# A change to a kernel

A Trainium2 kernel in Tile. Each change is traced through the code before it is run; then its result is given, and at the end why.

## The inputs

From the reference program:

~~~python
D_MODEL = 2048
BATCH = 1
SEQ = 256
DEPTH = 1
HEAD_DIM = 128
N_HEADS_DIFF = 6
N_HEADS_MOBA = 4
N_HEADS_DIL = 6
N_SELF_HEADS = N_HEADS_DIFF + N_HEADS_MOBA + N_HEADS_DIL
W_DIFF = N_HEADS_DIFF * HEAD_DIM
W_MOBA = N_HEADS_MOBA * HEAD_DIM
W_DIL = N_HEADS_DIL * HEAD_DIM
MIX_WIDTH = W_DIFF + W_MOBA + W_DIL
DIFF_QK_DIM = HEAD_DIM // 2
Q_BLOCK = 128
MOBA_BLOCK = 256
MOBA_TOPK = 3
MOBA_Q_CHUNK = 64
DIL_PAIRS = ((128, 1), (512, 4), (2048, 16))
DIL_BLOCK = 128
N_BUCKETS = 32
REL_MAX_DIST = 2048
N_MEM = 256
N_MEM_HEADS = 4
MEM_WIDTH = N_MEM_HEADS * HEAD_DIM
D_FF = 5632
CONV_WIDTH = 3
NORM_EPS = 1e-6
NEG_INF = -1e30
kernel_name = 'hybrid_diff_moba_dilated_trunk'
_drawn_inputs = setup_inputs
def setup_inputs(seed: int = 0) -> dict:
    key = jax.random.key(seed)
    ks = jax.random.split(key, 19)
    f32 = jnp.float32
    def w(k, shape, fan_in):
        return jax.random.normal(k, shape, f32) * fan_in ** -0.5
    def gain(k, shape):
        return 1.0 + 0.02 * jax.random.normal(k, shape, f32)
    return {
        'x': jax.random.normal(ks[0], (BATCH, SEQ, D_MODEL), f32),
        'mem': jax.random.normal(ks[1], (BATCH, N_MEM, D_MODEL), f32),
        'w_in': w(ks[2], (DEPTH, D_MODEL, 3 * MIX_WIDTH), D_MODEL),
        'w_out': w(ks[3], (DEPTH, MIX_WIDTH, D_MODEL), MIX_WIDTH),
        'g_mix': gain(ks[4], (DEPTH, D_MODEL)),
        'diff_lambda': 0.1 * jax.random.normal(ks[5], (DEPTH, 4, DIFF_QK_DIM), f32),
        'diff_subln': gain(ks[6], (DEPTH, HEAD_DIM)),
        'rel_bias_table': 0.3 * jax.random.normal(ks[7], (N_BUCKETS, N_SELF_HEADS), f32),
        'g_cross': gain(ks[8], (DEPTH, D_MODEL)),
        'g_mem': gain(ks[9], (DEPTH, D_MODEL)),
        'w_cq': w(ks[10], (DEPTH, D_MODEL, MEM_WIDTH), D_MODEL),
        'w_ckv': w(ks[11], (DEPTH, D_MODEL, 2 * MEM_WIDTH), D_MODEL),
        'w_co': w(ks[12], (DEPTH, MEM_WIDTH, D_MODEL), MEM_WIDTH),
        'g_ffn': gain(ks[13], (DEPTH, D_MODEL)),
        'w_up': w(ks[14], (DEPTH, D_MODEL, 2 * D_FF), D_MODEL),
        'conv_w': w(ks[15], (DEPTH, CONV_WIDTH, D_FF), CONV_WIDTH),
        'conv_b': 0.01 * jax.random.normal(ks[16], (DEPTH, D_FF), f32),
        'w_down': w(ks[17], (DEPTH, D_FF, D_MODEL), D_FF),
        'g_final': gain(ks[18], (D_MODEL,)),
    }
def setup_inputs(seed=0):
    import zlib
    import numpy as np
    out = dict(_drawn_inputs(seed))
    spreads = {}
    factors = {'g_mix': 3.32,
     'diff_subln': 5.417,
     'g_cross': 8.0,
     'g_mem': 8.0,
     'g_ffn': 4.043,
     'conv_b': 28.277,
     'g_final': 8.083}
    for name, (base, spread) in spreads.items():
        noise = np.random.default_rng([zlib.crc32(name.encode()), seed]).standard_normal(out[name].shape)
        drawn = base * np.exp(spread * noise) if base else spread * noise
        out[name] = __import__('jax').numpy.asarray(drawn.astype(out[name].dtype))
    for name, factor in factors.items():
        out[name] = (out[name] * factor).astype(out[name].dtype)
    return out
~~~

## The kernel

This version passes the check below. Parts that the changes do not touch are left out, as marked.

~~~python
import math
from contextlib import ExitStack
import numpy as np
import concourse.bass as bass
import concourse.tile as tile
from concourse import mybir
from concourse.masks import make_identity
from concourse._compat import with_exitstack
F32 = mybir.dt.float32
F32R = mybir.dt.float32r
AF = mybir.ActivationFunctionType
ALU = mybir.AluOpType
AX = mybir.AxisListType
P = 128
D = 2048
S = 256
NT = 2
KD = D // P
HA, HB, HC = 6, 4, 6
NH = HA + HB + HC
DFF = 5632
KF = DFF // P
CW = 3
NMH = 4
MW = NMH * P
NBUCK = 32
EPS = 1e-6
NEG = -1.0e30
LAM_INIT = 0.8 - 0.6 * math.exp(-0.3 * 0)
HALF = 1024
NRAW = 3
# ... lines 32 to 34 left out
MIX, MEM, CROSS, FFN = range(4)
BUCKET_AT = list(range(17)) + [22, 30, 40, 54, 73, 99, 134, 182, 246]
RL = 384
def bias_constants():
# ... lines 39 to 42 left out
    add = np.full((NH, RL), NEG, np.float32)
# ... lines 44 to 49 left out
def trunk(ctx, tc, x, mem, w_in, w_out, g_mix, diff_lambda, diff_subln, rel_bias_table, g_cross, g_mem,
          w_cq, w_ckv, w_co, g_ffn, w_up, conv_w, conv_b, w_down, g_final, onehot, biasadd, out):
    nc = tc.nc
    PE, DVE, ACT, POOL, SP = nc.tensor, nc.vector, nc.scalar, nc.gpsimd, nc.sync
    PSUM = bass.MemoryType.PSUM
    cst = ctx.enter_context(tc.tile_pool(name="cst", bufs=1))
    wpool = ctx.enter_context(tc.tile_pool(name="wpool", bufs=1))
    tmp = ctx.enter_context(tc.tile_pool(name="tmp", bufs=1))
    buf0 = ctx.enter_context(tc.tile_pool(name="buf0", bufs=1))
# ... lines 59 to 61 left out
    buf1 = att_ctx.enter_context(tc.tile_pool(name="buf1", bufs=1))
    head_ctx = ExitStack()
    pools = {"att": head_ctx.enter_context(tc.tile_pool(name="heads", bufs=1)), "nqk": 16, "nv": 2}
    ctx.enter_context(tc.manual_schedule())
    def acc_tile():
        return psum.tile([P, 512], F32, tag="acc", name="acc", bufs=NACC)
    def at_tile():
        return psum.tile([P, 512], F32, tag="at", name="at", bufs=8 - NACC)
    turn = [0]
    def any_tile():
        turn[0] += 1
        return (acc_tile if turn[0] % 8 < NACC else at_tile)()
# ... lines 74 to 81 stand in the diff
    def wsrc(w, row0, nk, col0, ncol):
        pitch = w.shape[-1]
        return bass.AP(tensor=w.tensor, offset=w.offset + row0 * pitch + col0,
                       ap=[[pitch, P], [P * pitch, nk], [1, ncol]])
    def load(p, parts=1):
        p.raw = wpool.tile([P, 2 * HALF], F32, tag="raw", name="raw", bufs=NRAW)
        at = 0
        for src in p.srcs:
            n = 1
            for _, c in src.ap[1:]:
                n *= c
            dst = p.raw[:, at:at + n]
            if len(src.ap) == 3:
                dst = dst.rearrange("p (k n) -> p k n", k=src.ap[1][1])
            if parts == 1:
                SP.dma_start(dst, src)
            else:
                m = src.ap[1][1] // 2
                for h in range(2):
                    half = bass.AP(tensor=src.tensor, offset=src.offset + h * m * src.ap[1][0],
                                   ap=[list(src.ap[0]), [src.ap[1][0], m], list(src.ap[2])])
# ... lines 103 to 118 stand in the diff
    POOL.memset(mhalf, -0.5)
    gT = cst.tile([P, 4, KD], F32, name="gT")
    def rstd_of(ss, n, width, r=None):
        ms = small(width, f"ms{width}")
        DVE.tensor_scalar(ms, ss, 1.0 / n, EPS, op0=ALU.mult, op1=ALU.add)
        if r is None:
# ... lines 125 to 159 stand in the diff
        def mm(pi):
            def f(p, h):
                hi, lo = (a.rearrange("p (k n) -> p k n", k=2) for a in p.parts[h])
                for n in range(4):
                    if pi == 0 and h == 0:
                        accs[n] = bank()
                    for j in range(2):
                        k = 4 * pi + 2 * h + j
                        xk = src()[:, k, :]
                        PE.matmul(accs[n], hi[:, j, n * P:(n + 1) * P], xk, start=(k == 0), stop=False)
                        PE.matmul(accs[n][:, :S], lo[:, j, n * P:(n + 1) * P], xk[:, :S], start=False,
                                  stop=(k == rows - 1))
                    if pi == rows // 4 - 1 and h == 1:
                        evac(n, accs[n])
            return f
        for pi in range(rows // 4):
            pieces.append(Piece([wsrc(w, pi * 512, 4, col0, 512)], mm(pi)))
    def astat_chunk(w, col0, ncol, src, evac, korder):
# ... lines 178 to 180 left out
        last = len(korder) // nk - 1
        def mm(pi):
            def f(p, h):
                hi, lo = (a.rearrange("p (k n) -> p k n", k=nkh) for a in p.parts[h])
                for t in range(NT):
                    if pi == 0 and h == 0:
                        accs[t] = acc_tile()
                    o = accs[t][:, :ncol]
                    for j in range(nkh):
                        i = nk * pi + nkh * h + j
                        k = korder[i]
                        xh = src()[:, k, t * P:(t + 1) * P]
                        xl = src()[:, k, S + t * P:S + (t + 1) * P]
                        PE.matmul(o, xh, hi[:, j, :], start=(i == 0), stop=False)
                        PE.matmul(o, xh, lo[:, j, :], start=False, stop=False)
                        PE.matmul(o, xl, hi[:, j, :], start=False, stop=(i == len(korder) - 1))
                    if pi == last and h == 1:
                        evac(t, o)
            return f
        for pi in range(last + 1):
            ks = korder[pi * nk:(pi + 1) * nk]
            srcs, at = [], 0
            while at < nk:
# ... lines 204 to 206 left out
                srcs.append(wsrc(w, ks[at] * P, n, col0, ncol))
                at += n
            pieces.append(Piece(srcs, mm(pi)))
    def merge(a):
        t = tmp.tile([P, S], F32, tag="mg", name="mg", bufs=4)
# ... lines 212 to 376 stand in the diff
            ncol = min(512, nheads * P - done)
            key = (tag, done // 512)
            def evac(t, o, key=key, ncol=ncol):
                if t == 0:
                    vN[key] = pools["att"].tile([P, NT, 512], F32, tag="v", name="v", bufs=pools["nv"])
# ... lines 382 to 391 stand in the diff
    group(C0, HC, HA + HB, "C", P ** -0.5)
# ... lines 393 to 413 stand in the diff
        def evac(t, o):
            xc = xbig[:, t, c * 512:(c + 1) * 512]
            DVE.tensor_tensor(xc, o, xc, op=ALU.add)
            square_sum(xc, ss[:, 4 * t + c:4 * t + c + 1])
        return evac
    korder = list(range(HA)) + list(range(HA + HB, NH)) + list(range(HA, HA + HB))
    astat_chunk(w_out, 0, 512, lambda: mixed["t"], add_out(0, ss1), korder)
    memdone = now()
    for c in range(1, 4):
        astat_chunk(w_out, c * 512, 512, lambda: mixed["t"], add_out(c, ss1), korder)
    ssm = small(8, "ssm", 1)
    memx = {}
    def load_mem(i):
# ... lines 427 to 539 stand in the diff
        o = outs[t, 2 * h + n]
        wh, wl = hi[:, n * 512:(n + 1) * 512], lo[:, n * 512:(n + 1) * 512]
        PE.matmul(o, ah, wh, start=(k == 0), stop=False)
        PE.matmul(o, ah, wl, start=False, stop=False)
        PE.matmul(o, al, wh, start=False, stop=(k == KF - 1))
    ss3 = small(8, "ss3", 1)
    fin = {}
    def down(k):
        def f(p, h):
            if k == 0 and h == 0:
                for t in range(NT):
                    for n in range(4):
                        outs[t, n] = any_tile()
            fin[k] = p
            if k < KF - TAIL:
                for t in range(NT):
                    for n in range(2):
                        down_mm(p, k, h, t, n)
            elif k == KF - 1 and h == 1:
                for t in range(NT):
                    for n in range(4):
                        for kk in range(KF - TAIL, KF):
                            down_mm(fin[kk], kk, n // 2, t, n % 2)
                        xc = xbig[:, t, n * 512:(n + 1) * 512]
                        DVE.tensor_tensor(xc, outs[t, n], xc, op=ALU.add)
                        square_sum(xc, ss3[:, 4 * t + n:4 * t + n + 1])
                        DVE.tensor_tensor(xc, xc, gfin["t"][:, n * 512:(n + 1) * 512], op=ALU.mult)
                    tot = small(1, "tot3", 2)
                    DVE.reduce_sum(tot, ss3[:, 4 * t:4 * t + 4], axis=AX.X)
                    r = rstd_of(tot, D, 1)
                    for n in range(4):
                        xc = xbig[:, t, n * 512:(n + 1) * 512]
                        if n % 2:
                            ACT.activation(xc, xc, AF.Copy, scale=r)
                        else:
                            DVE.tensor_scalar_mul(xc, xc, r)
                        SP.dma_start(out[t * P:(t + 1) * P, n * 512:(n + 1) * 512], xc)
# ... lines 577 to 588 stand in the diff
    nload = 0
    xv = x.rearrange("(t p) d -> p t d", p=P)
    for c in range(4):
        SP.dma_start(xbig[:, :, c * 512:(c + 1) * 512], xv[:, :, c * 512:(c + 1) * 512])
        if nload < NRAW:
            load(pieces[nload], 1 if nload else 2)
            nload += 1
    table = cst.tile([NBUCK, NH], F32, name="table")
    POOL.dma_start(table, rel_bias_table)
    oh = pools["att"].tile([P, RL], F32, tag="s", name="s", bufs=4)[:NBUCK]
    POOL.dma_start(oh, onehot)
    badd = pools["att"].tile([P, RL], F32, tag="s", name="s", bufs=4)[:NH]
    POOL.dma_start(badd, biasadd)
    lp = pools["att"].tile([P, S], F32, tag="on", name="on", bufs=2).rearrange("p (a b) -> p a b", a=4)
    POOL.dma_start(lp, bass.AP(tensor=diff_lambda.tensor, offset=diff_lambda.offset, ap=[[0, P], [64, 4], [1, 64]]))
    subg = cst.tile([P, 1], F32, name="subg")
    POOL.dma_start(subg, bass.AP(tensor=diff_subln.tensor, offset=diff_subln.offset, ap=[[1, P], [1, 1]]))
    cw = pools["att"].tile([P, NT, 512], F32, tag="v", name="v", bufs=pools["nv"])[:KF, 0, :].rearrange("p (j n) -> p j n", j=CW + 1)
    POOL.dma_start(cw[:, :CW, :], conv_w.rearrange("j (n p) -> n j p", p=P))
    POOL.dma_start(cw[:, CW, :], conv_b.rearrange("(n p) -> n p", p=P))
    convT = cst.tile([P, KF, CW + 1], F32, name="convT")
    pg = at_tile()
    PE.transpose(pg[:, :4 * KD], g4, ident[:4 * KD, :4 * KD])
# ... lines 612 to 630 stand in the diff
        e = small(2, "lamsum", 1)
        for i in range(2):
            j = tmp.tile([P, 64], F32, tag="lj", name="lj", bufs=1)
            DVE.tensor_tensor_reduce(out=j, in0=lp[:, 2 * i, :], in1=lp[:, 2 * i + 1, :], scale=1.0, scalar=0.0,
                                     op0=ALU.mult, op1=ALU.add, accum_out=e[:, i:i + 1])
        ACT.activation(e, e, AF.Exp)
        DVE.tensor_tensor(lam, e[:, 0:1], e[:, 1:2], op=ALU.subtract)
        DVE.tensor_scalar_add(lam, lam, LAM_INIT)
        pr = at_tile()
        PE.matmul(pr[:NH, :RL], table, oh, start=True, stop=True)
        rev = pools["att"].tile([P, RL], F32, tag="s", name="s", bufs=4)[:NH]
        DVE.tensor_tensor(rev, pr[:NH, :RL], badd, op=ALU.add)
        POOL.dma_start(bias_dram, rev[:, None, :].to_broadcast([NH, P, RL]))
        pc = at_tile()
# ... lines 645 to 663 stand in the diff
         "w_co", "g_ffn", "w_up", "conv_w", "conv_b", "w_down"}
def kernel(**inputs):
    import concourse.bacc as bacc
    from concourse.bass_utils import run_bass_kernel_spmd
# ... lines 668 to 674 left out
    onehot, add = bias_constants()
    arrays["in_onehot"], arrays["in_biasadd"] = onehot, add
    for name, a in arrays.items():
        args.append(nc.dram_tensor(name, a.shape, mybir.dt.from_np(a.dtype), kind="ExternalInput").ap())
    args.append(nc.dram_tensor("out_0", (S, D), F32, kind="ExternalOutput").ap())
# ... lines 680 to 683 left out
~~~

## The check

Each version is built for the chip and then run in the instruction-level simulator with its race detector on. The run must end, and the outputs must be finite and agree with the reference within bounds. A version can fail by a data race, a semaphore race, a deadlock, NaN or inf, wrong values, a read of memory that it has not written, or a refusal by the build. The simulator fills memory that was never written with NaN and refuses most reads of bytes that still belong to an earlier tile. Tile gives a tile its slot at its first write; tiles of one tag take their slots in the order in which the code first writes them, while other ready work may be reordered; a deadlock over slots is found when the kernel is built.

## Change 1, to the kernel above

~~~diff
--- before.py
+++ after.py
@@ -74,8 +74,8 @@
     def small(n, name, bufs=4):
         return tmp.tile([P, n], F32, tag=f"sm_{name}", name=name, bufs=bufs)
     class Piece:
-        def __init__(self, srcs, mm, split=None):
-            self.srcs, self.mm, self.split = srcs, mm, split
+        def __init__(self, srcs, mm, extra=None):
+            self.srcs, self.mm, self.extra = srcs, mm, extra
             self.raw = None
             self.parts = [None, None]
     pieces = []
@@ -103,16 +103,26 @@
                     SP.dma_start(dst[:, h * m:(h + 1) * m, :], half)
             at += n
         assert at == 2 * HALF
-    def split(p, h):
-        if p.split is not None:
-            p.split(p, h)
-            return
-        src = p.raw[:, h * HALF:(h + 1) * HALF]
+    def split_hi(p, h):
         hi = wpool.tile([P, HALF], F32R, tag="hi", name="hi", bufs=NSPLIT)
         lo = wpool.tile([P, HALF], F32R, tag="lo", name="lo", bufs=NSPLIT)
-        ACT.copy(hi, src)
-        DVE.tensor_tensor(lo, src, hi.bitcast(F32), op=ALU.subtract)
+        ACT.copy(hi, p.raw[:, h * HALF:(h + 1) * HALF])
         p.parts[h] = (hi, lo)
+        if p.extra is not None and h == 0:
+            p.extra[0]()
+    def split_lo(p, h):
+        hi, lo = p.parts[h]
+        DVE.tensor_tensor(lo, p.raw[:, h * HALF:(h + 1) * HALF], hi.bitcast(F32), op=ALU.subtract)
+        if p.extra is not None and h == 0:
+            p.extra[1]()
+    pre, post = {}, {}
+    def before(i, f):
+        pre.setdefault(i, []).append(f)
+    def after(i, f):
+        post.setdefault(i, []).append(f)
+    def now():
+        return 2 * len(pieces)
+    cur = [0]
     ident = cst.tile([P, P], F32, name="ident")
     make_identity(nc, ident)
     mhalf = cst.tile([P, 1], F32, name="mhalf")
@@ -125,35 +135,52 @@
             r = small(width, f"rstd{width}")
         POOL.tensor_tensor(r, ms, mhalf.to_broadcast([P, width]) if width > 1 else mhalf, op=ALU.pow)
         return r
-    def put(src, g, dst, t, c):
-        p = at_tile()
-        for j in range(4):
-            PE.transpose(p[:, j * P:(j + 1) * P], src[:, j * P:(j + 1) * P], ident)
-        xg = tmp.tile([P, 4, P], F32, tag="xg", name="xg", bufs=3)
-        gain = gT[:, g, 4 * c:4 * c + 4]
-        DVE.tensor_tensor(xg, p.rearrange("p (k n) -> p k n", k=4), gain[:, :, None].to_broadcast([P, 4, P]),
-                          op=ALU.mult)
-        hi = dst[:, 4 * c:4 * c + 4, t * P:(t + 1) * P]
-        lo = dst[:, 4 * c:4 * c + 4, S + t * P:S + (t + 1) * P]
-        ACT.copy(hi, xg)
-        DVE.tensor_tensor(lo, xg, hi.bitcast(F32), op=ALU.subtract)
+    def put_steps(src, g, dst, t, c):
+        st = {}
+        def turn():
+            st["p"] = at_tile()
+            for j in range(4):
+                PE.transpose(st["p"][:, j * P:(j + 1) * P], src()[:, j * P:(j + 1) * P], ident)
+        def gain():
+            st["x"] = tmp.tile([P, 4, P], F32, tag="xg", name="xg", bufs=3)
+            gk = gT[:, g, 4 * c:4 * c + 4]
+            DVE.tensor_tensor(st["x"], st["p"].rearrange("p (k n) -> p k n", k=4),
+                              gk[:, :, None].to_broadcast([P, 4, P]), op=ALU.mult)
+        def high():
+            st["hi"] = dst()[:, 4 * c:4 * c + 4, t * P:(t + 1) * P]
+            ACT.copy(st["hi"], st["x"])
+        def low():
+            lo = dst()[:, 4 * c:4 * c + 4, S + t * P:S + (t + 1) * P]
+            DVE.tensor_tensor(lo, st["x"], st["hi"].bitcast(F32), op=ALU.subtract)
+        return turn, gain, high, low
+    def put(i, src, g, dst, t, c):
+        turn, gain, high, low = put_steps(src, g, dst, t, c)
+        after(i, turn)
+        before(i + 1, gain)
+        after(i + 1, high)
+        before(i + 2, low)
     rcol, rrow = {}, {}
-    def norm_factors(key, ss):
-        tot = small(2, "tot")
-        DVE.reduce_sum(tot, ss.rearrange("p (t c) -> p t c", t=2), axis=AX.X)
-        rcol[key] = tmp.tile([P, 2], F32, name=f"rcol_{key}")
-        rstd_of(tot, D, 2, rcol[key])
-        if key == "last":
-            return
-        p = at_tile()
-        for t in range(NT):
-            PE.matmul(p[:, t * P:(t + 1) * P], rcol[key][:, t:t + 1].to_broadcast([P, P]), ident, start=True,
-                      stop=True)
-        rrow[key] = tmp.tile([P, S], F32, tag="rrow", name="rrow", bufs=2)
-        ACT.copy(rrow[key], p[:, :S])
-    def square_sum(src, acc):
+    def norm_factors(i, key, ss):
+        st = {}
+        def column():
+            tot = small(2, "tot")
+            DVE.reduce_sum(tot, ss.rearrange("p (t c) -> p t c", t=2), axis=AX.X)
+            rcol[key] = tmp.tile([P, 2], F32, name=f"rcol_{key}")
+            rstd_of(tot, D, 2, rcol[key])
+        def turn():
+            st["p"] = at_tile()
+            for t in range(NT):
+                PE.matmul(st["p"][:, t * P:(t + 1) * P], rcol[key][:, t:t + 1].to_broadcast([P, P]), ident,
+                          start=True, stop=True)
+        def row():
+            rrow[key] = tmp.tile([P, S], F32, tag="rrow", name="rrow", bufs=2)
+            ACT.copy(rrow[key], st["p"][:, :S])
+        before(i, column)
+        after(i + 1, turn)
+        after(i + 2, row)
+    def square_sum(src, acc, n=512):
         junk = tmp.tile([P, 512], mybir.dt.bfloat16, tag="junk", name="junk", bufs=2)
-        ACT.activation(junk, src, AF.Square, accum_out=acc)
+        ACT.activation(junk[:, :n], src, AF.Square, accum_out=acc)
     def wstat_chunk(w, col0, ncol, src, evac, rows=KD, bank=acc_tile):
         accs = [None] * 4
         assert ncol == 512
@@ -212,165 +239,197 @@
         ACT.copy(t, a[:, S:])
         DVE.tensor_tensor(t, a[:, :S], t, op=ALU.add)
         return t
-    def merge_to(dst, a, scale, row):
-        DVE.scalar_tensor_tensor(dst, merge(a), scale, row, op0=ALU.mult, op1=ALU.mult)
+    def merge_to(n, place, a, scale, key):
+        m = merge(a)
+        before(cur[0] + 1 + n // 2, lambda: DVE.scalar_tensor_tensor(place(), m, scale, rrow[key], op0=ALU.mult,
+                                                                     op1=ALU.mult))
     qT, kT, vN = {}, {}, {}
+    hT = {}
     mixed = {}
     cross = {}
     lam = small(1, "lam", 1)
     bias_dram = dram.tile([NH, P, RL], F32, name="bias_dram")
-    BT, ST = {}, {}
+    BT = {}
     def load_bias(h):
-        BT[h] = pools["att"].tile([P, S], F32, tag="bias", name="bias", bufs=4)
+        BT[h] = pools["att"].tile([P, S], F32, tag="bias", name="bias", bufs=5)
         src = bass.AP(tensor=bias_dram.tensor, offset=bias_dram.offset + h * P * RL + 127,
                       ap=[[RL - 1, P], [1, S]])
         SP.dma_start(BT[h], src)
-    def store_mixed(h, dst, o, scale=None):
-        hi, lo = dst[:, h, :S], dst[:, h, S:]
-        if scale is None:
-            ACT.activation(hi, o, AF.Copy)
-            DVE.tensor_tensor(lo, o, hi.bitcast(F32), op=ALU.subtract)
-        else:
-            ACT.activation(hi, o, AF.Copy, scale=scale)
-            DVE.scalar_tensor_tensor(lo, o, scale, hi.bitcast(F32), op0=ALU.mult, op1=ALU.subtract)
+    def store_high(h, dst, o, scale=1.0):
+        ACT.activation(dst[:, h, :S], o, AF.Copy, scale=scale)
+    def store_low(h, dst, o, scale=1.0):
+        DVE.scalar_tensor_tensor(dst[:, h, S:], o, scale, dst[:, h, :S].bitcast(F32), op0=ALU.mult,
+                                 op1=ALU.subtract)
+    SEG = (slice(0, P), slice(P, 3 * P))
     def scores(q, k, lo=0, hi=P):
         sp = at_tile()
-        PE.matmul(sp[:, :P], q[lo:hi, :P], k[lo:hi, :P], start=True, stop=True)
-        PE.matmul(sp[:, P:3 * P], q[lo:hi, P:], k[lo:hi, :], start=True, stop=True)
+        PE.matmul(sp[:, SEG[0]], q[lo:hi, :P], k[lo:hi, :P], start=True, stop=True)
+        PE.matmul(sp[:, SEG[1]], q[lo:hi, P:], k[lo:hi, :], start=True, stop=True)
         return sp
-    def exps(sp, b, m, l, o):
+    def biased(sp, b, nm):
         s = pools["att"].tile([P, RL], F32, tag="s", name="s", bufs=4)
-        DVE.tensor_tensor_reduce(out=s[:, :P], in0=sp[:, :P], in1=b[:, P:], scale=1.0, scalar=-3.0e38,
-                                 op0=ALU.add, op1=ALU.max, accum_out=m[:, o:o + 1])
-        DVE.tensor_tensor_reduce(out=s[:, P:3 * P], in0=sp[:, P:3 * P], in1=b, scale=1.0, scalar=-3.0e38,
-                                 op0=ALU.add, op1=ALU.max, accum_out=m[:, o + 1:o + 2])
-        nm = small(2, "nm")
-        DVE.tensor_scalar_mul(nm, m[:, o:o + 2], -1.0)
-        for t, sl in enumerate((slice(0, P), slice(P, 3 * P))):
-            ACT.activation(s[:, sl], s[:, sl], AF.Exp, bias=nm[:, t:t + 1], accum_out=l[:, o + t:o + t + 1])
+        m = small(2, "m")
+        for t, bt in enumerate((b[:, P:], b)):
+            DVE.tensor_tensor_reduce(out=s[:, SEG[t]], in0=sp[:, SEG[t]], in1=bt, scale=1.0, scalar=-3.0e38,
+                                     op0=ALU.add, op1=ALU.max, accum_out=m[:, t:t + 1])
+        DVE.tensor_scalar_mul(nm, m, -1.0)
         return s
+    def exps(s, nm, l):
+        for t in range(2):
+            ACT.activation(s[:, SEG[t]], s[:, SEG[t]], AF.Exp, bias=nm[:, t:t + 1], accum_out=l[:, t:t + 1])
     def transposed(s):
         pt = at_tile()
         for j in range(3):
             PE.transpose(pt[:, j * P:(j + 1) * P], s[:, j * P:(j + 1) * P], ident)
+        return pt
+    def copied(pt):
         t = pools["att"].tile([P, RL], F32, tag="pt", name="pt", bufs=2)
         ACT.copy(t, pt[:, :3 * P])
         return t
-    SEG = (slice(0, P), slice(P, 3 * P))
-    def plain_head(h, v, vcol):
-        def s1():
-            ST[h] = scores(qT[h], kT[h])
-            m, l = small(2, "m2"), small(2, "l2")
-            s = exps(ST[h], BT[h], m, l, 0)
+    def set_in(st, key, f):
+        st[key] = f()
+    def plain_head(i, h, v, vcol, ipv=0):
+        st = {}
+        def softmax():
+            st["nm"], st["l"] = small(2, "nm"), small(2, "l2")
+            st["s"] = biased(st["sp"], BT[h], st["nm"])
+        def normal():
             r = small(2, "r2")
-            DVE.reciprocal(r, l)
-            for t in range(2):
-                DVE.tensor_scalar_mul(s[:, SEG[t]], s[:, SEG[t]], r[:, t:t + 1])
-            ST[h] = s
-        def s2():
-            ST[h] = transposed(ST[h])
-        def s3():
-            pt, vv = ST.pop(h), vN[v]
-            o = at_tile()
+            DVE.reciprocal(r, st["l"])
+            for t in range(2):
+                DVE.tensor_scalar_mul(st["s"][:, SEG[t]], st["s"][:, SEG[t]], r[:, t:t + 1])
+        def pv():
+            pt, vv = st["pt"], vN[v]
+            st["o"] = o = at_tile()
             c = slice(vcol * P, (vcol + 1) * P)
             PE.matmul(o[:, :S], vv[:, 0, c], pt[:, :S], start=True, stop=False)
             PE.matmul(o[:, P:S], vv[:, 1, c], pt[:, S:3 * P], start=False, stop=True)
-            store_mixed(h, mixed["t"], o[:, :S])
-        return [s1, s2, s3]
-    def diff_head(h, v, vcol):
-        def s1():
-            sp = [scores(qT[h], kT[h], 64 * c, 64 * c + 64) for c in range(2)]
-            m, l = small(4, "m4"), small(4, "l4")
-            s = [exps(sp[c], BT[h], m, l, 2 * c) for c in range(2)]
-            r = small(4, "r4")
-            DVE.reciprocal(r, l)
-            rl = small(2, "rl")
+        after(i, lambda: set_in(st, "sp", lambda: scores(qT[h], kT[h])))
+        before(i + 1, softmax)
+        after(i + 1, lambda: exps(st["s"], st["nm"], st["l"]))
+        before(i + 2, normal)
+        after(i + 2, lambda: set_in(st, "tp", lambda: transposed(st["s"])))
+        after(i + 3, lambda: set_in(st, "pt", lambda: copied(st["tp"])))
+        j = max(i + 4, ipv)
+        after(j, pv)
+        after(j + 1, lambda: store_high(h, mixed["t"], st["o"][:, :S]))
+        before(j + 2, lambda: store_low(h, mixed["t"], st["o"][:, :S]))
+    def diff_head(i, h, v, vcol):
+        st = {}
+        def score():
+            st["sp"] = [scores(qT[h], kT[h], 64 * c, 64 * c + 64) for c in range(2)]
+        def softmax():
+            st["nm"], st["l"] = small(4, "nm4"), small(4, "l4")
+            st["s"] = [biased(st["sp"][c], BT[h], st["nm"][:, 2 * c:2 * c + 2]) for c in range(2)]
+        def exp():
+            for c in range(2):
+                exps(st["s"][c], st["nm"][:, 2 * c:2 * c + 2], st["l"][:, 2 * c:2 * c + 2])
+        def normal():
+            r, rl = small(4, "r4"), small(2, "rl")
+            DVE.reciprocal(r, st["l"])
             DVE.tensor_scalar_mul(rl, r[:, 2:], lam)
-            for t in range(2):
-                DVE.tensor_scalar_mul(s[1][:, SEG[t]], s[1][:, SEG[t]], rl[:, t:t + 1])
-                DVE.scalar_tensor_tensor(s[0][:, SEG[t]], s[0][:, SEG[t]], r[:, t:t + 1], s[1][:, SEG[t]],
+            s0, s1 = st["s"]
+            for t in range(2):
+                DVE.tensor_scalar_mul(s1[:, SEG[t]], s1[:, SEG[t]], rl[:, t:t + 1])
+            for t in range(2):
+                DVE.scalar_tensor_tensor(s0[:, SEG[t]], s0[:, SEG[t]], r[:, t:t + 1], s1[:, SEG[t]],
                                          op0=ALU.mult, op1=ALU.subtract)
-            ST[h] = s[0]
-        def s2():
-            ST[h] = transposed(ST[h])
-        def s3():
-            pt, vv = ST[h], vN[v]
-            o = at_tile()
+        def pv():
+            pt, vv = st["pt"], vN[v]
+            st["o"] = o = at_tile()
             c = slice(vcol * P, (vcol + 1) * P)
             PE.matmul(o[:, :P], pt[:, :P], vv[:, 0, c], start=True, stop=True)
             PE.matmul(o[:, P:S], pt[:, P:S], vv[:, 0, c], start=True, stop=False)
             PE.matmul(o[:, P:S], pt[:, S:3 * P], vv[:, 1, c], start=False, stop=True)
-            ss = small(2, "ss2")
-            for t in range(2):
-                square_sum_small(o[:, t * P:(t + 1) * P], ss[:, t:t + 1])
-            r = rstd_of(ss, P, 2)
-            on = pools["att"].tile([P, S], F32, tag="on", name="on", bufs=2)
-            for t in range(2):
-                DVE.tensor_scalar_mul(on[:, t * P:(t + 1) * P], o[:, t * P:(t + 1) * P], r[:, t:t + 1])
-            ST[h] = on
-        def s4():
-            on = ST.pop(h)
-            o = at_tile()
-            for t in range(2):
-                PE.transpose(o[:, t * P:(t + 1) * P], on[:, t * P:(t + 1) * P], ident)
-            store_mixed(h, mixed["t"], o[:, :S], scale=subg)
-        return [s1, s2, s3, s4]
-    def square_sum_small(src, acc):
-        junk = tmp.tile([P, 512], mybir.dt.bfloat16, tag="junk", name="junk", bufs=2)
-        ACT.activation(junk[:, :P], src, AF.Square, accum_out=acc)
-    def cross_head(h):
-        def s1():
-            sp = at_tile()
+        def square():
+            st["ss"] = small(2, "ss2")
+            for t in range(2):
+                square_sum(st["o"][:, t * P:(t + 1) * P], st["ss"][:, t:t + 1], P)
+        def factor():
+            st["r"] = rstd_of(st["ss"], P, 2)
+        def subnorm():
+            st["on"] = pools["att"].tile([P, S], F32, tag="on", name="on", bufs=2)
+            for t in range(2):
+                DVE.tensor_scalar_mul(st["on"][:, t * P:(t + 1) * P], st["o"][:, t * P:(t + 1) * P],
+                                      st["r"][:, t:t + 1])
+        def turn():
+            st["ot"] = at_tile()
+            for t in range(2):
+                PE.transpose(st["ot"][:, t * P:(t + 1) * P], st["on"][:, t * P:(t + 1) * P], ident)
+        after(i, score)
+        before(i + 1, softmax)
+        after(i + 1, exp)
+        before(i + 2, normal)
+        after(i + 2, lambda: set_in(st, "tp", lambda: transposed(st["s"][0])))
+        after(i + 3, lambda: set_in(st, "pt", lambda: copied(st["tp"])))
+        after(i + 4, pv)
+        after(i + 5, square)
+        before(i + 6, factor)
+        before(i + 7, subnorm)
+        after(i + 7, turn)
+        after(i + 8, lambda: store_high(h, mixed["t"], st["ot"][:, :S], subg))
+        before(i + 9, lambda: store_low(h, mixed["t"], st["ot"][:, :S], subg))
+    def cross_head(i, h, ipv):
+        st = {}
+        def score():
+            st["sp"] = sp = at_tile()
             for t in range(2):
                 PE.matmul(sp[:, t * S:(t + 1) * S], qT["x", h][:, t * P:(t + 1) * P], kT["x", h], start=True,
                           stop=True)
-            m, nm, l, r = small(2, "m2"), small(2, "nm"), small(2, "l2"), small(2, "r2")
-            DVE.tensor_reduce(m, sp.rearrange("p (t n) -> p t n", t=2), axis=AX.X, op=ALU.max)
-            DVE.tensor_scalar_mul(nm, m, -1.0)
-            s = pools["att"].tile([P, 512], F32, tag="s", name="s", bufs=4)
+        def maxima():
+            m, st["nm"] = small(2, "m"), small(2, "nm")
+            DVE.tensor_reduce(m, st["sp"].rearrange("p (t n) -> p t n", t=2), axis=AX.X, op=ALU.max)
+            DVE.tensor_scalar_mul(st["nm"], m, -1.0)
+        def exp():
+            st["s"] = pools["att"].tile([P, 512], F32, tag="s", name="s", bufs=4)
+            st["l"] = small(2, "l2")
             for t in range(2):
                 sl = slice(t * S, (t + 1) * S)
-                ACT.activation(s[:, sl], sp[:, sl], AF.Exp, bias=nm[:, t:t + 1], accum_out=l[:, t:t + 1])
-            DVE.reciprocal(r, l)
+                ACT.activation(st["s"][:, sl], st["sp"][:, sl], AF.Exp, bias=st["nm"][:, t:t + 1],
+                               accum_out=st["l"][:, t:t + 1])
+        def normal():
+            r = small(2, "r2")
+            DVE.reciprocal(r, st["l"])
             for t in range(2):
                 sl = slice(t * S, (t + 1) * S)
-                DVE.tensor_scalar_mul(s[:, sl], s[:, sl], r[:, t:t + 1])
-            ST["x", h] = s
-        def s2():
-            s = ST["x", h]
-            pt = at_tile()
+                DVE.tensor_scalar_mul(st["s"][:, sl], st["s"][:, sl], r[:, t:t + 1])
+        def turn():
+            st["tp"] = at_tile()
             for t in range(2):
                 for kb in range(2):
-                    PE.transpose(pt[:, (2 * kb + t) * P:(2 * kb + t + 1) * P],
-                                 s[:, (2 * t + kb) * P:(2 * t + kb + 1) * P], ident)
-            t = pools["att"].tile([P, 512], F32, tag="ptx", name="ptx", bufs=4)
-            ACT.copy(t, pt)
-            ST["x", h] = t
-        def s3():
-            pt, vv = ST.pop(("x", h)), vN["x"]
-            o = at_tile()
+                    PE.transpose(st["tp"][:, (2 * kb + t) * P:(2 * kb + t + 1) * P],
+                                 st["s"][:, (2 * t + kb) * P:(2 * t + kb + 1) * P], ident)
+        def copy():
+            st["pt"] = pools["att"].tile([P, 512], F32, tag="ptx", name="ptx", bufs=4)
+            ACT.copy(st["pt"], st["tp"])
+        def pv():
+            vv = vN["x", h // 2]
+            st["o"] = o = at_tile()
+            c = slice((h % 2) * P, (h % 2 + 1) * P)
             for kb in range(2):
-                PE.matmul(o[:, :S], vv[:, kb, h * P:(h + 1) * P], pt[:, kb * S:(kb + 1) * S], start=(kb == 0),
+                PE.matmul(o[:, :S], vv[:, kb, c], st["pt"][:, kb * S:(kb + 1) * S], start=(kb == 0),
                           stop=(kb == 1))
-            store_mixed(h, cross["t"], o[:, :S])
-        return [s1, s2, s3]
-    hT = {}
-    side = {}
-    def at_half(i, f):
-        side.setdefault(i, []).append(f)
-    def now():
-        return 2 * len(pieces)
-    x1 = {}
+            if h == 0:
+                cross["t"] = pools["att"].tile([P, NMH, 2 * S], F32R, tag="crossT", name="crossT")
+        after(i, score)
+        before(i + 1, maxima)
+        after(i + 1, exp)
+        before(i + 2, normal)
+        after(i + 2, turn)
+        after(i + 3, copy)
+        after(ipv, pv)
+        after(ipv, lambda: store_high(h, cross["t"], st["o"][:, :S]))
+        after(ipv, lambda: store_low(h, cross["t"], st["o"][:, :S]))
     def group(col0, nheads, h0, tag, qscale):
         def put(dst, h, scale):
-            def f(a):
+            def f(n, a):
                 dst[h] = pools["att"].tile([P, S], F32, tag="qk", name="qk", bufs=pools["nqk"])
-                merge_to(dst[h], a, scale, rrow["x"])
+                merge_to(n, lambda: dst[h], a, scale, "x")
             return f
         puts = [put(qT, h0 + i, qscale) for i in range(nheads)] + [put(kT, h0 + i, 1.0) for i in range(nheads)]
         for c in range(2 * nheads // 4):
             wstat_chunk(w_in, col0 + c * 512, 512, lambda: hT["h"],
-                        lambda n, a, c=c: puts[4 * c + n](a))
+                        lambda n, a, c=c: puts[4 * c + n](n, a))
         vcol = col0 + 2 * nheads * P
         done = 0
         while done < nheads * P:
@@ -382,10 +441,6 @@
                 ACT.activation(vN[key][:, t, :ncol], o, AF.Copy, scale=rcol["x"][:, t:t + 1])
             astat_chunk(w_in, vcol + done, ncol, lambda: hT["h"], evac, list(range(KD)))
             done += ncol
-    def spread(heads, start, every, gap):
-        for i, stages in enumerate(heads):
-            for s, f in enumerate(stages):
-                at_half(start + i * every + s * gap, f)
     A0, B0, C0 = 0, 3 * HA * P, 3 * (HA + HB) * P
     group(A0, HA, 0, "A", 64 ** -0.5)
     startA = now()
@@ -393,21 +448,19 @@
     startC = now()
     group(B0, HB, HA, "B", P ** -0.5)
     startB = now() - 8
-    headsA = [diff_head(h, ("A", h // 4), h % 4) for h in range(HA)]
-    headsC = [plain_head(HA + HB + h, ("C", h // 4), h % 4) for h in range(HC)]
-    headsB = [plain_head(HA + h, ("B", 0), h) for h in range(HB)]
-    for i in range(HA):
-        at_half(max(0, startA - 6 + 2 * i), lambda h=i: load_bias(h))
-    for i in range(HC):
-        at_half(startC - 6 + 2 * i, lambda h=HA + HB + i: load_bias(h))
-    for i in range(HB):
-        at_half(startB - 4 + 2 * i, lambda h=HA + i: load_bias(h))
-    spread(headsA, startA, 3, 3)
-    spread(headsC, startC, 2, 2)
-    for i, (f1, f2, f3) in enumerate(headsB):
-        at_half(startB + 2 * i + 1, f1)
-        at_half(startB + 2 * i + 3, f2)
-        at_half(startB + max(2 * i + 5, 8 + i), f3)
+    order = []
+    for h in range(HA):
+        order.append((startA + 6 * h, h))
+        diff_head(startA + 6 * h, h, ("A", h // 4), h % 4)
+    for j in range(HC):
+        order.append((startC + 3 * j, HA + HB + j))
+        plain_head(startC + 3 * j, HA + HB + j, ("C", j // 4), j % 4)
+    for j in range(HB):
+        i = startB + (0, 2, 3, 5)[j]
+        order.append((i, HA + j))
+        plain_head(i, HA + j, ("B", 0), j, startB + 8)
+    for i, h in order:
+        after(i - 6, lambda h=h: load_bias(h))
     ss1 = small(8, "ss1", 1)
     xbig = cst.tile([P, NT, D], F32, name="xbig")
     def add_out(c, ss):
@@ -427,113 +480,107 @@
         memx[i] = cst.tile([P, D // 2], F32, tag="mem", name="memx")
         t, h = divmod(i, 2)
         SP.dma_start(memx[i], mem[t * P:(t + 1) * P, h * (D // 2):(h + 1) * (D // 2)])
-    def put_mem(i, c):
-        if (i, c) == (0, 0):
-            hT["mem"] = buf0.tile([P, KD, 2 * S], F32R, tag="hT", name="hT")
+    def new_mem():
+        hT["mem"] = buf0.tile([P, KD, 2 * S], F32R, tag="hT", name="hT")
+    after(8, lambda: load_mem(0))
+    before(memdone, new_mem)
+    for i in range(4):
         t, h = divmod(i, 2)
-        m = memx[i][:, c * 512:(c + 1) * 512]
-        square_sum(m, ssm[:, 2 * i + c:2 * i + c + 1])
-        put(m, MEM, hT["mem"], t, 2 * h + c)
-    at_half(8, lambda: load_mem(0))
-    for i in range(4):
         for c in range(2):
-            at_half(memdone + 6 * i + 2 * c, lambda i=i, c=c: put_mem(i, c))
+            def part(i=i, c=c):
+                return memx[i][:, c * 512:(c + 1) * 512]
+            after(memdone + 6 * i + 2 * c,
+                  lambda i=i, c=c, part=part: square_sum(part(), ssm[:, 2 * i + c:2 * i + c + 1]))
+            put(memdone + 6 * i + 2 * c, part, MEM, lambda: hT["mem"], t, 2 * h + c)
         if i:
-            at_half(memdone + 6 * i - 4, lambda i=i: load_mem(i))
-    at_half(memdone + 21, lambda: norm_factors("mem", ssm))
+            after(memdone + 6 * i - 4, lambda i=i: load_mem(i))
+    norm_factors(memdone + 22, "mem", ssm)
     def open_cross():
         head_ctx.close()
         pools.update(att=att_ctx.enter_context(tc.tile_pool(name="cross", bufs=1)), nqk=8, nv=1)
     startX = now()
-    at_half(startX - 1, open_cross)
+    after(startX - 1, open_cross)
     wstat_chunk(w_ckv, 0, 512, lambda: hT["mem"], lambda n, a: put_qk(kT, n, a, 1.0, "mem"))
     def put_qk(dst, n, a, scale, key):
         dst["x", n] = pools["att"].tile([P, S], F32, tag="qk", name="qk", bufs=pools["nqk"])
-        merge_to(dst["x", n], a, scale, rrow[key])
-    def put_x1(t, c):
-        if (t, c) == (0, 0):
-            hT["h1"] = buf1.tile([P, KD, 2 * S], F32R, tag="hT", name="hT")
-        put(xbig[:, t, c * 512:(c + 1) * 512], CROSS, hT["h1"], t, c)
+        merge_to(n, lambda: dst["x", n], a, scale, key)
+    def xpart(t, c):
+        return lambda: xbig[:, t, c * 512:(c + 1) * 512]
+    def new_h1():
+        hT["h1"] = buf1.tile([P, KD, 2 * S], F32R, tag="hT", name="hT")
+    before(startX, new_h1)
     for i in range(8):
-        at_half(startX + i, lambda t=i % 2, c=i // 2: put_x1(t, c))
-    at_half(startX + 6, lambda: norm_factors("x1", ss1))
+        put(startX + i, xpart(i % 2, i // 2), CROSS, lambda: hT["h1"], i % 2, i // 2)
+    norm_factors(startX + 8, "x1", ss1)
     wstat_chunk(w_cq, 0, 512, lambda: hT["h1"], lambda n, a: put_qk(qT, n, a, P ** -0.5, "x1"))
     startV = now()
-    def evac_v(t, o):
-        if t == 0:
-            vN["x"] = pools["att"].tile([P, NT, 512], F32, tag="v", name="v", bufs=pools["nv"])
-        ACT.activation(vN["x"][:, t, :], o, AF.Copy, scale=rcol["mem"][:, t:t + 1])
-    astat_chunk(w_ckv, MW, 512, lambda: hT["mem"], evac_v, list(range(KD)))
+    def evac_v(u):
+        def f(t, o):
+            if t == 0:
+                vN["x", u] = pools["att"].tile([P, NT, S], F32, tag="v", name="v", bufs=2)
+            ACT.activation(vN["x", u][:, t, :], o, AF.Copy, scale=rcol["mem"][:, t:t + 1])
+        return f
+    for u in range(2):
+        astat_chunk(w_ckv, MW + u * S, S, lambda: hT["mem"], evac_v(u), list(range(KD)))
     for h in range(NMH):
-        f1, f2, f3 = cross_head(h)
-        at_half(startV + h, f1)
-        at_half(startV + h + 3, f2)
-        at_half(startV + 7, f3)
-    def new_cross():
-        cross["t"] = pools["att"].tile([P, NMH, 2 * S], F32R, tag="crossT", name="crossT")
-    at_half(startV, new_cross)
+        cross_head(startV + h, h, startV + (5, 6, 7, 7)[h])
     ss2 = small(8, "ss2x", 1)
     startO = now()
     for c in range(4):
         astat_chunk(w_co, c * 512, 512, lambda: cross["t"], add_out(c, ss2), list(range(NMH)))
     startF = now()
     ffn = {}
-    def put_x2(t, c):
-        if (t, c) == (0, 0):
-            hT["h2"] = buf0.tile([P, KD, 2 * S], F32R, tag="hT", name="hT")
-        put(xbig[:, t, c * 512:(c + 1) * 512], FFN, hT["h2"], t, c)
+    def new_h2():
+        hT["h2"] = buf0.tile([P, KD, 2 * S], F32R, tag="hT", name="hT")
+    before(startO + 1, new_h2)
     for c in range(4):
         for t in range(NT):
-            at_half(startO + 2 * c + 2 + t, lambda t=t, c=c: put_x2(t, c))
+            put(startO + 2 * c + 2 + t, xpart(t, c), FFN, lambda: hT["h2"], t, c)
     def open_ffn():
         att_ctx.close()
         f = ctx.enter_context(tc.tile_pool(name="ffn", bufs=1))
         ffn["p"] = f
         ffn["a"] = f.tile([P, KF, S], F32, name="a")
-    at_half(startF, open_ffn)
-    at_half(startF + 4, lambda: norm_factors("x2", ss2))
+    after(startF, open_ffn)
+    norm_factors(startF + 2, "x2", ss2)
     gate = {}
-    def evac_g(n, a):
-        f = ffn["p"]
-        g = f.tile([P, S], F32, tag="g", name="g", bufs=2)
-        DVE.tensor_tensor(g, merge(a), rrow["x2"], op=ALU.mult)
-        c = f.tile([P, S], F32, tag="c", name="c", bufs=2)
-        DVE.tensor_scalar(c, g, convT[:, n, CW - 1:CW], convT[:, n, CW:CW + 1], op0=ALU.mult, op1=ALU.add)
-        for j in range(1, CW):
-            DVE.scalar_tensor_tensor(c[:, j:], g[:, :S - j], convT[:, n, CW - 1 - j:CW - j], c[:, j:],
-                                     op0=ALU.mult, op1=ALU.add)
-        s = f.tile([P, S], F32, tag="silu", name="silu", bufs=6)
-        ACT.activation(s, c, AF.Silu)
-        gate[n] = s
-    def evac_u(n, a):
-        f = ffn["p"]
-        u = f.tile([P, S], F32, tag="u", name="u", bufs=2)
-        DVE.tensor_tensor(u, merge(a), rrow["x2"], op=ALU.mult)
-        DVE.tensor_tensor(ffn["a"][:, n, :], u, gate.pop(n), op=ALU.mult)
+    def evac_g(c, n, a):
+        m = merge(a)
+        k = 4 * c + n
+        def conv():
+            DVE.tensor_tensor(m, m, rrow["x2"], op=ALU.mult)
+            gate[k] = y = ffn["p"].tile([P, S], F32, tag="y", name="y", bufs=6)
+            DVE.tensor_scalar(y, m, convT[:, k, CW - 1:CW], convT[:, k, CW:CW + 1], op0=ALU.mult, op1=ALU.add)
+            for j in range(1, CW):
+                DVE.scalar_tensor_tensor(y[:, j:], m[:, :S - j], convT[:, k, CW - 1 - j:CW - j], y[:, j:],
+                                         op0=ALU.mult, op1=ALU.add)
+        before(cur[0] + 1 + n, conv)
+        after(cur[0] + 1 + n, lambda: ACT.activation(gate[k], gate[k], AF.Silu))
+    def evac_u(c, n, a):
+        m = merge(a)
+        k = 4 * c + n
+        def gated():
+            DVE.tensor_tensor(m, m, rrow["x2"], op=ALU.mult)
+            DVE.tensor_tensor(ffn["a"][:, k, :], m, gate.pop(k), op=ALU.mult)
+        before(cur[0] + 1 + n, gated)
     for c in range(DFF // 512):
-        wstat_chunk(w_up, c * 512, 512, lambda: hT["h2"], lambda n, a, c=c: evac_g(4 * c + n, a),
+        wstat_chunk(w_up, c * 512, 512, lambda: hT["h2"], lambda n, a, c=c: evac_g(c, n, a),
                     bank=any_tile)
-        wstat_chunk(w_up, DFF + c * 512, 512, lambda: hT["h2"], lambda n, a, c=c: evac_u(4 * c + n, a),
+        wstat_chunk(w_up, DFF + c * 512, 512, lambda: hT["h2"], lambda n, a, c=c: evac_u(c, n, a),
                     bank=any_tile)
     startD = now()
     outs = {}
     parts = {}
     TAIL = 2
-    def a_parts(k):
+    def a_high(k):
         f = ffn["p"]
         hi = f.tile([P, S], F32R, tag="ah", name="ah", bufs=4)
         lo = f.tile([P, S], F32R, tag="al", name="al", bufs=4)
         ACT.copy(hi, ffn["a"][:, k, :])
+        parts[k] = hi, lo
+    def a_low(k):
+        hi, lo = parts[k]
         DVE.tensor_tensor(lo, ffn["a"][:, k, :], hi.bitcast(F32), op=ALU.subtract)
-        parts[k] = hi, lo
-    def down_split(k):
-        def f(p, h):
-            if h == 0:
-                a_parts(k)
-            p.split = None
-            split(p, h)
-            p.split = f
-        return f
     def down_mm(p, k, h, t, n):
         hi, lo = p.parts[h]
         ah, al = (a[:, t * P:(t + 1) * P] for a in parts[k])
@@ -577,12 +624,12 @@
         return f
     for k in range(KF):
         src = bass.AP(tensor=w_down.tensor, offset=w_down.offset + k * P * D, ap=[[D, P], [1, D]])
-        pieces.append(Piece([src], down(k), down_split(k)))
+        pieces.append(Piece([src], down(k), (lambda k=k: a_high(k), lambda k=k: a_low(k))))
     gfin = {}
     def load_final():
         gfin["t"] = ffn["p"].tile([P, D], F32, name="gfin")
         SP.dma_start(gfin["t"], bass.AP(tensor=g_final.tensor, offset=g_final.offset, ap=[[0, P], [1, D]]))
-    at_half(startF + 4, load_final)
+    after(startF + 4, load_final)
     g4 = pools["att"].tile([P, S], F32, tag="on", name="on", bufs=2)[:4 * KD, :P]
     for i, g in enumerate((g_mix, g_mem, g_cross, g_ffn)):
         ACT.dma_start(g4[i * KD:(i + 1) * KD, :], g.rearrange("(k p) -> k p", p=P))
@@ -612,19 +659,20 @@
     DVE.tensor_copy(gT.rearrange("p g k -> p (g k)"), pg[:, :4 * KD])
     hT["h"] = buf0.tile([P, KD, 2 * S], F32R, tag="hT", name="hT")
     ss0 = small(8, "ss0", 1)
-    def put_x(t, c):
-        put(xbig[:, t, c * 512:(c + 1) * 512], MIX, hT["h"], t, c)
     def square_x(c):
         for t in range(NT):
             square_sum(xbig[:, t, c * 512:(c + 1) * 512], ss0[:, 4 * t + c:4 * t + c + 1])
-    for t in range(NT):
-        put_x(t, 0)
+    def put_x(c):
+        steps = [put_steps(xpart(t, c), MIX, lambda: hT["h"], t, c) for t in range(NT)]
+        for fs in zip(*steps):
+            for f in fs:
+                f()
+    put_x(0)
     for c in range(1, 4):
-        for t in range(NT):
-            at_half(2 * c - 2, lambda t=t, c=c: put_x(t, c))
+        after(max(0, c - 1), lambda c=c: put_x(c))
     for c in range(4):
-        at_half(c + 1, lambda c=c: square_x(c))
-    at_half(4, lambda: norm_factors("x", ss0))
+        after(c + 1, lambda c=c: square_x(c))
+    norm_factors(5, "x", ss0)
     mixed["t"] = buf1.tile([P, KD, 2 * S], F32R, tag="hT", name="hT")
     def setup_small():
         DVE.tensor_scalar_mul(subg, subg, 1.0 - LAM_INIT)
@@ -645,19 +693,27 @@
         for j in range(CW + 1):
             PE.transpose(pc[:, j * KF:(j + 1) * KF], cw[:, j, :], ident[:KF, :KF])
         DVE.tensor_copy(convT.rearrange("p n j -> p j n"), pc[:, :(CW + 1) * KF].rearrange("p (j n) -> p j n", n=KF))
-    at_half(8, setup_small)
+    after(9, setup_small)
     nsplit = 0
     for i in range(2 * len(pieces)):
+        cur[0] = i
+        new = []
         while nsplit < min(2 * len(pieces), i + 1 + min(LEAD, i + 1)):
             while nload < len(pieces) and nload <= nsplit // 2 + 1:
                 load(pieces[nload])
                 nload += 1
-            split(pieces[nsplit // 2], nsplit % 2)
+            new.append((pieces[nsplit // 2], nsplit % 2))
             nsplit += 1
+        for p, h in new:
+            split_hi(p, h)
+        for f in pre.pop(i, []):
+            f()
+        for p, h in new:
+            split_lo(p, h)
         pieces[i // 2].mm(pieces[i // 2], i % 2)
-        for f in side.pop(i, []):
+        for f in post.pop(i, []):
             f()
-    assert not side, sorted(side)
+    assert not pre and not post, (sorted(pre), sorted(post))
 _INS = ["x", "mem", "w_in", "w_out", "g_mix", "diff_lambda", "diff_subln", "rel_bias_table", "g_cross", "g_mem",
         "w_cq", "w_ckv", "w_co", "g_ffn", "w_up", "conv_w", "conv_b", "w_down", "g_final"]
 _DROP = {"x", "mem", "w_in", "w_out", "g_mix", "diff_lambda", "diff_subln", "g_cross", "g_mem", "w_cq", "w_ckv",
~~~

### Trace

1. Hunks in order.
 - `Piece`: `split` becomes `extra`.
 - `split` becomes `split_hi` (ACT) and `split_lo` (DVE), with `before`/`after` lists, `now` and `cur`.
 - `put`, `norm_factors` and `square_sum` become steps spread over several halves (tags `at`, `xg`, `rrow`).
 - `merge_to` defers its DVE write by 1 or 2 halves; `bias` gets 5 buffers.
 - The heads become steps using tags `s`, `pt`, `on`, `at`, `sm_*`, `v`, `ptx` and `crossT`.
 - Group scheduling: A heads every 6 halves, C heads every 3, B heads at 0, 2, 3, 5.
 - Mem, cross and FFN parts move to steps; V of the cross attention is split into two 256-column chunks.
 - `w_down` gets `a_high`/`a_low`; the x part and the main loop are rewritten.

2. Start of the kernel. `put_x(0)` runs before the loop, and c=1, 2, 3 run after halves 0, 1, 2. The first chunk reads k=4,5 at half 2, k=8 at half 4 and k=12 at half 6, all later. The last `square_x` is after half 4, `column` before 5, `turn` after 6, `row` after 7. The first `merge_to` use of `rrow["x"]` is before half 8. In order.

3. Splits. `split_hi` creates `hi` and `lo`; ACT writes `hi`, then DVE writes `lo` before the same iteration's `mm`. `p.parts[h]` is set before either is read. `extra[0]` sets `parts[k]`, and `extra[1]` reads it later in that iteration. The last `gated` runs before startD+3, and `a_high` for k=40 to 43 comes far later. Closed.

4. Mem and cross. `memdone` to `startX` is 3 chunks of 8 halves, so startX = memdone+24. The last mem put ends before memdone+22. `rrow["mem"]` is written after startX and first used before startX+8. The x1 puts for c=3 end before startX+9, and `w_cq` reads k=12 at startX+14. `vN["x", 1]` comes from the second V chunk, ahead of the probabilities of heads 2 and 3. The chunk depth is computed on lines left out; with 2048 elements per partition a 256-column piece holds 8 rows, so the chunks end at startV+3 and startV+7, and heads 0 and 1 read after startV+5 and startV+6. Closed.

5. FFN. The c=3 put for t=1 starts at startO+9 = startF+1 and ends before startF+3; the up chunk reads k=12 at startF+6. `rrow["x2"]` is written after startF+4 and first used before startF+8. `y` has 6 buffers: four are live from one gate chunk to the following up chunk, and `gate.pop` frees them before the next gate chunk. Closed.

6. `bias` with 5 buffers, at the tightest point: loads are issued 6 halves before each head. At startC+15 the live ones are C4 or C5 and B0 to B3, at most 5, and C4's softmax is before startC+13. Closed.

7. `v`, two buffers. C's first V evacuates at startA+31 into A's first slot, last read by head 3's `pv` after startA+22. C's second evacuates at startA+35 into A's second, last read by head 5 after startA+34. Closed, though by a single half.

8. `qk`, 16 buffers (`"nqk": 16`, unchanged). Do the slower A heads still free q and k in time? Group A writes 12 tiles in order: 0 to 5 are `qT[0..5]`, 6 to 11 are `kT[0..5]`. `startA` follows the whole of group A, so group C's three wstat chunks occupy startA to startA+23 and evacuate at +7, +15 and +23.
 - Chunk 0 takes tiles 12 to 15, the free slots.
 - Chunk 1 takes tiles 16 to 19, the slots of `qT[0..3]`.
 - Chunk 2 takes tiles 20 to 23, the slots of `qT[4]`, `qT[5]`, `kT[0]`, `kT[1]`.

9. The only reader of `qT[h]` is `score`, registered by `after(i, score)` with `diff_head(startA + 6 * h, ...)`: reads come after +0, +6, +12, +18, +24, +30. Writes come from `before(cur[0] + 1 + n // 2, ...)`. Chunk 1 with cur=+15: n=0,1 before +16 and n=2,3 before +17. Tile 19 (n=3) needs `qT[3]`, read only after +18. Chunk 2 with cur=+23: n=0,1 before +24. Tile 20 needs `qT[4]`, read after +24; tile 21 needs `qT[5]`, read after +30. The old code had `spread(headsA, startA, 3, 3)`, whose last score was at +15, before chunk 2's evacuation.

10. Can the DVE write of tile 21 wait harmlessly for the PE score at +30? It is listed before +24. Behind it on DVE stand `split_lo` of that and later iterations, head 4's `softmax` before +25 and `normal` before +26. On PE, ahead of head 5's score, stand head 4's transposes after +26, which read `st["s"][0]` from that `normal`, and the matmuls of halves up to +30, which read those `lo` tiles. LEAD is on a line left out, but the transposes alone already close the loop: DVE write waits for PE score +30, which waits for PE transpose +26, which waits for DVE `normal` behind the write. The Trainium skill's PSUM page says the VectorE queue is strict FIFO, so the chip does not pass the blocked write.

11. Could the builder move ready work ahead of it? The kernel enters `tc.manual_schedule()`, which points to the written order being kept. If DVE work were moved past the write, the data dependencies alone form no cycle, since C's `kT` tiles are needed only in group C's heads. This leaves some chance of passing.

12. Forecast: the late `score` reads against the 16 `qk` slots are met first, a slot cycle on DVE and PE at startA+24, found by the build or as a hang. No other place examined failed. If the builder reorders, the next riskiest access is the `v` slot in step 7, closed by head 5's `pv` after startA+34.

Verdict before the run: it deadlocks (chance of passing: 17 in 100).

### Result

The version deadlocked.

~~~text
DeadlockException: Deadlock detected!
Tile pt_3061 (needed by I-3062, InstTensorCopy from kernel.py::287) is waiting for a slot of tag 'pt' (without tag= or offset=, a tile's tag is its name) of pool 'heads' (bufs=2); all of that tag's slots are held by pt_2962, pt_3027.
Tile raw_3145 (needed by I-3146, InstDMACopy from kernel.py::97) is waiting for a slot of tag 'raw' (without tag= or offset=, a tile's tag is its name) of pool 'wpool' (bufs=3); all of that tag's slots are held by raw_2969, raw_3036, raw_3092.
If the tiles on a line above must be live at the same time, raise bufs= for their tag or give some of them another tag.
  line 736, in kernel: with tile.TileContext(nc) as tc:
~~~

## Trying a fix

`pt_3061`, needed by ACT's copy in `copied` (I-3062), finds both `pt` slots held by `pt_2962` and `pt_3027`. Offsets `(0, 2, 3, 5)` place group B's copies after startB+3, +5, +6 and +8, while `ipv` holds the first three `pv` until startB+8. The third copy therefore waits for B0's or B1's `pv`. Those read `vN["B", 0]`, which ACT writes in `evac` at startB+7, behind the blocked copy: a cycle. The old third copy came after startB+7, behind that `evac`. `raw_3145` is likely a consequence: splits stall. The message names no `qk` wait; each score frees both q and k. The repair must put the third copy behind B0's `pv`. Starting the last two heads at +5 and +6 does so without more SBUF; groups A and C consume each `pt` one half later.

~~~diff
--- before.py
+++ after.py
@@ -457,5 +457,5 @@
         plain_head(startC + 3 * j, HA + HB + j, ("C", j // 4), j % 4)
     for j in range(HB):
-        i = startB + (0, 2, 3, 5)[j]
+        i = startB + (0, 2, 5, 6)[j]
         order.append((i, HA + j))
         plain_head(i, HA + j, ("B", 0), j, startB + 8)
~~~

B2's copy now follows startB+8, where B0's and B1's `pv` are registered first; B3's follows +9, after B2's `pv`. At most two `pt` tiles are live. B3's low part is stored before startB+12, ahead of the `w_out` reads of B heads at +14 and +15. Bias loads move later and stay within 5 buffers. The `at` count rests on left-out `NACC`; a later fault hidden by this one remains the main risk. Chance of passing: 83 in 100.

The patched version passed the check.

The run confirms that starting B2 at startB+5 and B3 at +6 cures the deadlock for the check with two `pt` slots; the patched version was not run on a chip. It gives up those two heads' earlier starts. That the repair "must put the third copy behind B0's `pv`" is too strict: before the change the copy stood ahead of that `pv` but behind the evacuation at startB+7, which is enough to break this cycle. The `at` count, resting on left-out `NACC`, is not confirmed beyond this pass. No other printed place needs the same mend.

## Why change 1 failed

A stage that fills a slot may not wait for a last read that needs work queued behind it on the same engine. Here both the third copy into `pt` and the evacuation of V run on ACT, in written order, and the `pv` of B0 or B1 that would free a slot needs that evacuation. Before the change, the half in which the third copy stood placed it after that evacuation; its two slots were no more than now.

On a chip. The build stops while the instructions are being ordered, so no program exists and nothing reaches a chip.

The trace in hindsight. A deadlock was forecast, but by a wrong cause: tag `qk`, not `pt`. Step 1 listed `pt`; no step counted it.

Step 9, "Tile 20 needs `qT[4]`": false, as are its claims for tiles 19 and 21. Tile takes any free slot, and each score frees both `qT[h]` and `kT[h]`. Scores to +18 free eight; tiles 16 to 21 need six, and 22 and 23 make eight. Step 8's slots for chunks 1 and 2 and step 10's loop fall with it, as does step 12, "a slot cycle on DVE and PE at startA+24". The patched version keeps 16 `qk` slots and passes, so that fault is not there.

Step 5, "frees them before the next gate chunk": the pops run before halves 0 to 3 of that chunk. The step's "Closed" still holds, since the next `y` tiles are written eight halves later.

Two smaller slips change nothing. Step 1 counts `square_sum` among the functions spread over halves, but the diff only gives it a width `n`. Step 4, "ahead of the probabilities of heads 2 and 3": those are normalised before startV+4 and startV+5, while `vN["x", 1]` is evacuated at startV+7; it is ahead only of their `pv`.

Step 10 noted `LEAD` as left out; the result does not need it. The order kept under `manual_schedule`, guessed in step 11, fits the message.

To carry over. When stages are moved in the written order, count for each tag the tiles between write and last read, and check whether that last read needs work queued behind the blocked write on the same engine. Count every tag, and treat freed slots as interchangeable.
